# A change to a kernel

A Trainium2 kernel in raw Bass. Each change is traced through the code before it is run; then its result is given, and at the end why.

## The inputs

From the reference program:

~~~python
D_MODEL = 1024
BATCH = 1
SEQ = 512
DEPTH = 1
CHUNK = 64
D_MIX = D_MODEL
HEAD_DIM = 64
N_HEADS_A = 8
N_HEADS_B = 8
D_A = N_HEADS_A * HEAD_DIM
D_B = N_HEADS_B * HEAD_DIM
SG_BLOCK = 128
Q_BLOCK = 128
D_FF = 2816
CONV_W = 3
EPS = 1e-6
D_IN = 2 * D_A + 3 * D_B + N_HEADS_B
D_MIX_2 = D_MODEL
DN_WIDTH = D_MIX_2 // 2
DN_HEAD_K = 128
DN_HEAD_V = 128
DN_HEADS = DN_WIDTH // DN_HEAD_V
CONV_WIDTH = 4
DF_WIDTH = D_MIX_2 - DN_WIDTH
DF_HEAD_QK = 64
DF_HEAD_V = 2 * DF_HEAD_QK
DF_HEADS = DF_WIDTH // DF_HEAD_V
DN_QK = DN_HEADS * DN_HEAD_K
DN_V = DN_HEADS * DN_HEAD_V
DF_QK = DF_HEADS * 2 * DF_HEAD_QK
DF_V = DF_HEADS * DF_HEAD_V
COL_SIZES = (DN_QK, DN_QK, DN_V, DN_V, DN_HEADS, DN_HEADS, DF_QK, DF_QK, DF_V, DF_V)
IN_COLS = sum(COL_SIZES)
COL_OFFSETS = tuple(int(o) for o in np.cumsum(COL_SIZES)[:-1])
_drawn_inputs = setup_inputs
def setup_inputs(seed=0):
    out = dict(first_inputs(seed))
    for name, value in second_inputs(seed + 1).items():
        if name != "x":
            out[name + "_2"] = value
    return out
def setup_inputs(seed=0):
    import zlib
    import numpy as np
    out = dict(_drawn_inputs(seed))
    spreads = {}
    factors = {'norm_mix_g': 2.924,
     'sg_ln_g': 7.09,
     'norm_ffn_g': 4.031,
     'b_conv': 3.631,
     'dn_out_gain_2': 2.917,
     'q_gain_2': 7.882,
     'k_gain_2': 7.853,
     'lambda_q1_2': 6.177,
     'lambda_k1_2': 8.0,
     'df_out_gain_2': 3.71}
    for name, (base, spread) in spreads.items():
        noise = np.random.default_rng([zlib.crc32(name.encode()), seed]).standard_normal(out[name].shape)
        drawn = base * np.exp(spread * noise) if base else spread * noise
        out[name] = __import__('jax').numpy.asarray(drawn.astype(out[name].dtype))
    for name, factor in factors.items():
        out[name] = (out[name] * factor).astype(out[name].dtype)
    return out
~~~

## The kernel

This version passes the check below. Parts that the changes do not touch are left out, as marked.

~~~python
from contextlib import ExitStack
import numpy as np
import concourse.bass as bass
from concourse import mybir
F32 = mybir.dt.float32
F32R = mybir.dt.float32r
ALU = mybir.AluOpType
ACT = mybir.ActivationFunctionType
AX_X = mybir.AxisListType.X
P = 128
T = 512
D = 1024
KC = D // P
NB = T // P
HD = 64
CH = 64
FF = 2816
NFF = FF // P
EPS = 1e-6
NEG = -1e30
LEVELS = 6
# ... lines 22 to 24 left out
U_F = 8
U_QK = 9
U_UA = 17
U_WO = 21
U_UP = 29
U_DN = U_UP + 2 * NFF
U_BA = U_DN + NFF
U_KQV = U_BA + 1
U_DFV = U_KQV + 12
U_DFQK = U_DFV + 4
U_Z = U_DFQK + 8
U_WO2 = U_Z + 8
UNITS = U_WO2 + 8
RING = 4
G_F = 0
G_QK = 1
G_UA = 9
G_WO = 13
G_UP = 21
G_DN = G_UP + 2 * NFF
G_BA = G_DN + KC
G_KQV = G_BA + 1
G_DFQK = G_KQV + 12
G_Z = G_DFQK + 8
G_WO2 = G_Z + 8
# ... lines 50 to 54 left out
C_GMIX, C_GFFN, C_GFIN, C_GN2 = (_cols(KC) for _ in range(4))
C_SGG = _cols(4)
C_FCW = _cols(2 * NFF * 3)
C_FCB = _cols(2 * NFF)
C_DCW = _cols(12 * 4)
C_FB, C_ALOG, C_DTB, C_DNG, C_QG, C_KG, C_DFG = (_cols(1) for _ in range(7))
C_LAM = _cols(4)
NPAR = _at
K_ID, K_ONE, K_HALF, K_CAUSAL, K_GNEG, K_LV = 0, 128, 256, 384, 896, 1024
NCON = K_LV + 128 * LEVELS
MIX1_ORDER = [
    ("qk", 0), ("qk", 1), ("A", 0), ("qk", 2), ("qk", 3),
    ("A", 1), ("qk", 4), ("B", 0), ("qk", 5), ("C", 0),
    ("A", 2), ("qk", 6), ("B", 1), ("qk", 7), ("C", 1),
    ("A", 3), ("u", 0), ("B", 2), ("u", 1), ("C", 2),
# ... lines 70 to 76 stand in the diff
def _prepare(b):
    unit = [("dfqk", 2 * b + n) for n in range(4)]
    return ([("T", b), ("T", b + 1), unit[0]] + _level(b, 0) + _level(b, 1) + [unit[1]] + _level(b, 2)
            + [unit[2]] + _level(b, 3) + [unit[3]] + _level(b, 4) + _level(b, 5) + [("W", b), ("W", b + 1)])
# ... lines 81 to 100 stand in the diff
       ("z", 3), ("z", 4), ("z", 5), ("z", 6), ("z", 7), ("silu", 0)]
    + [("out", t) for t in range(8)]
)
PCOL = [P * i * (i + 1) // 2 for i in range(NB)]
PALL = P * NB * (NB + 1) // 2
def build(nc, x_t, wstream, params, consts, sgw_t, sgb, out_t):
    with ExitStack() as ctx:
        here = [16512]
        def place(name, shape, dt, at=None):
            size = 4 * int(np.prod(shape[1:]))
            if at is None:
                at = here[0]
                here[0] += (size + 31) // 32 * 32
            return nc.alloc_sbuf_tensor_at(name, shape, dt, offset=at)
        def sem(name):
            return ctx.enter_context(nc.semaphore(name))
        X = place("X", [P, KC, T], F32)
        GH = place("GH", [P, KC, T], F32R)
        GL = place("GL", [P, KC, T], F32R)
# ... lines 120 to 122 left out
        CON = place("CON", [P, NCON], F32)
        PAR = place("PAR", [P, NPAR], F32)
        RB = place("RB", [P, T], F32)
        SM = place("SM", [P, 320], F32)
        arena = here[0]
# ... lines 128 to 143 stand in the diff
        YC = place("YC", [P, 2, T], F32, arena + 88 * KB + 4128)
# ... lines 145 to 150 stand in the diff
        EG = place("EG", [P, 4, T], F32, arena + 24 * KB)
        AQK = place("AQK", [P, NB, 4, P], F32, arena + 32 * KB)
        KDEC = place("KDEC", [P, NB, 4, P], F32, arena + 40 * KB)
        TR = arena + 48 * KB
# ... lines 155 to 157 left out
        YM = place("YM", [P, 2, 4, P], F32, TR + 12 * KB)
# ... lines 159 to 161 left out
        R1 = place("R1", [P, T], F32, TR + 5 * KB)
        R2 = place("R2", [P, T], F32, TR + 7 * KB)
        R3 = place("R3", [P, T], F32, TR + 9 * KB)
        BR = place("BR", [P, T], F32, TR + 11 * KB)
# ... lines 166 to 169 left out
        DQ = place("DQ", [P, 4, T], F32, arena + 72 * KB)
        DK = place("DK", [P, 4, T], F32, arena + 80 * KB)
        DV = place("DV", [P, NB, 512], F32, arena + 88 * KB)
        RS = place("RS", [P, T], F32, arena + 96 * KB)
# ... lines 174 to 176 left out
        ST = place("ST", [P, 4, P], F32, arena + 96 * KB)
        SQO = place("SQO", [P, 8, T], F32, TR)
        PS = [ctx.enter_context(nc.psum_tensor(f"bank{b}", [P, 512], F32)) for b in range(8)]
        EPSC = SM[:, 0:4]
        RCOL = SM[:, 4:8]
        MX = SM[:, 8:24].rearrange("p (a b) -> p a b", a=2)
        SU = SM[:, 24:40].rearrange("p (a b) -> p a b", a=2)
        RC = SM[:, 40:56].rearrange("p (a b) -> p a b", a=2)
        LP, LE, NEGLAM = SM[:, 56:58], SM[:, 58:60], SM[:, 60:61]
        EA = SM[:, 61:62]
        S1 = SM[:, 62:64]
# ... lines 188 to 193 stand in the diff
        IDENT, ONES, HALF = (CON[:, c:c + P] for c in (K_ID, K_ONE, K_HALF))
        CAUSAL = CON[:, K_CAUSAL:K_CAUSAL + 512]
        GNEG = CON[:, K_GNEG:K_GNEG + P]
        def level_mask(l):
            return CON[:, K_LV + P * l:K_LV + P * (l + 1)]
        def par(c, n=1, p0=0, p1=P):
            return PAR[p0:p1, c:c + n]
# ... lines 201 to 212 stand in the diff
        v_chain, a_chain = sem("v_chain"), sem("a_chain")
        eps_made = sem("eps_made")
# ... lines 215 to 222 left out
        pt_mm, pt_freed, pv_made, attended = (sem(n) for n in ("pt_mm", "pt_freed", "pv_made", "attended"))
        gate_mm, gated = sem("gate_mm"), sem("gated")
        conv_started, conv_made = sem("conv_started"), sem("conv_made")
        silu_ff, ff_made, ah_made, al_made = (sem(n) for n in ("silu_ff", "ff_made", "ah_made", "al_made"))
        down_done = sem("down_done")
        lam_prod, lam_mm, lam_exp, lam_made = (sem(n) for n in ("lam_prod", "lam_mm", "lam_exp", "lam_made"))
        ba_v, ba_a, rows_ready = sem("ba_v"), sem("ba_a"), sem("rows_ready")
# ... lines 230 to 249 left out
        def bank_of(g):
            return PS[g % 2]
# ... lines 252 to 264 stand in the diff
                    sp.dma_start(RAW[:, 2 * s:2 * s + 2, :],
                                 wstream[bass.ds(2 * i + s, 1)].rearrange("o p (a n) -> p (o a) n", a=2))\
                      .then_inc(w_landed[s], 16)
            for m in range(KC):
                sp.wait_ge(gemm_freed, G_WO2 + m + 1)
                sp.dma_start(out_t[P * m:P * (m + 1), :], X[:, m, :]).then_inc(stored, 16)
            sp.wait_ge(stored, 16 * KC)
        @block.gpsimd
        def _(pool):
            def split(slot, done, unit):
# ... lines 275 to 289 left out
        def _(pe):
            def three(out, w, x, k, first, last, flip=False):
                (wh, wl), (xh, xl) = w, x
                for n, (a, b) in enumerate(((wh, xh), (wh, xl), (wl, xh))):
                    if flip:
                        a, b = b, a
                    mm = pe.matmul(out, a, b, start=(first and n == 0), stop=(last and n == 2))
                return mm
# ... lines 298 to 311 stand in the diff
                    for kk in range(2):
                        k = 2 * (u - u0) + kk
                        pe.wait_ge(gl_made, split0 + k + 1)
                        for b in range(NB):
                            mm = three(PS[banks[b]][:, :], ring(u, kk, 512),
                                       (GH[:, k, P * b:P * (b + 1)], GL[:, k, P * b:P * (b + 1)]),
                                       k, k == 0, k == KC - 1, flip=True)
                    mm.then_inc(unit_done, 1)
            def token_sums(out, src, groups=ONES[:, 0:1]):
                n = groups.shape[1]
                for b in range(NB):
                    mm = pe.matmul(out[:, n * b:n * (b + 1)], src[:, P * b:P * (b + 1)], groups, start=True, stop=True)
                return mm
            def over_rows(out, column):
                for b in range(NB):
                    mm = pe.matmul(out[:, P * b:P * (b + 1)], column(b), IDENT, start=True, stop=True)
                return mm
            def sum_squares(n):
                pe.wait_ge(sq_added, KC * (n + 1))
                token_sums(PS[7], ACC).then_inc(ss_made, 1)
            def spread_rms(n):
                pe.wait_ge(rcol_made, n + 1)
                over_rows(PS[7], lambda b: RCOL[:, b:b + 1].to_broadcast([P, P])).then_inc(rb_mm, 1)
            pe.wait_ge(con_landed, 16)
            product_tokens(U_VB, (2, 3, 4, 5), 0)
            sum_squares(0)
            pe.wait_ge(rms_made, 1)
            spread_rms(0)
# ... lines 340 to 346 stand in the diff
                    pe.wait_ge(ncb_made, h)
                pe.matmul(PS[7][:, :], IDENT[0:8, h:h + 1].to_broadcast([8, P]), FR[0:8, 2, :],
                          start=True, stop=True).then_inc(ncb_mm, 1)
                pe.wait_ge(gemm_freed, G_QK + 2 * (h // 2) + 2)
# ... lines 351 to 377 left out
            def gate(p):
# ... lines 379 to 381 left out
                if p >= 2:
                    pe.wait_ge(gated, p - 1)
                for b in range(NB):
                    for e in range(2):
                        hh = 2 * p + e
                        mm = pe.matmul(PS[p % 2][64 * e:64 * e + 64, P * b:P * (b + 1)],
                                       VA[:, b, 64 * hh:64 * (hh + 1)], SGW[:, hh, :], start=True, stop=True)
# ... lines 389 to 397 stand in the diff
                    turn(n)
                elif what == "C":
# ... lines 400 to 418 stand in the diff
                pe.wait_ge(gemm_freed, G_DN + m - 1)
                for c in range(NFF):
                    n = NFF * m + c
# ... lines 422 to 424 left out
                    if m == 0:
                        pe.wait_ge(al_made, c + 1)
                    mm = three(bank_of(G_DN + m)[:, :], ring(u, n % 8), (AH[:, c, :], AL[:, c, :]), c, c == 0, c == NFF - 1)
                    if n % 8 == 7:
# ... lines 429 to 439 stand in the diff
            def rows_to_columns():
                pe.wait_ge(rows_ready, 1)
# ... lines 442 to 579 left out
            def spread_out(t):
# ... lines 581 to 583 left out
                over_rows(PS[(2, 3, 5)[t % 3]], lambda b: OC[:, t, b:b + 1].to_broadcast([P, P])).then_inc(o_bc, 1)
            for what, n in MIX2_ORDER:
# ... lines 586 to 599 stand in the diff
                elif what == "l2b":
                    spread_norm(n)
                elif what == "dfqk":
                    if n >= 1:
# ... lines 604 to 610 stand in the diff
                    token_major(n)
                elif what == "Y":
# ... lines 613 to 628 left out
                elif what == "C":
                    df_attend(n)
# ... lines 631 to 652 stand in the diff
                if KC * n + k >= 1:
                    act.wait_ge(sq_added, KC * n + k)
                act.activation(SQ[:, 0, :], X[:, k, :], ACT.Square).then_inc(sq_made, 1)
            def root(n):
                act.wait_ge(ss_made, n + 1)
                act.activation(RCOL, PS[7][:, 0:NB], ACT.Sqrt, scale=1.0 / D, bias=EPSC[:, 0:1])\
                   .then_inc(rms_made, 1)
# ... lines 660 to 671 stand in the diff
            for b in range(NB):
                act.activation(VB[:, b, :], PS[2 + b][:, :], ACT.Copy, scale=RCOL[:, b:b + 1]).then_inc(vb_freed, 1)
            act.wait_ge(unit_done, U_VA + 4)
            for b, bank in enumerate((6, 7, 0, 1)):
                act.activation(VA[:, b, :], PS[bank][:, :], ACT.Gelu, scale=RCOL[:, b:b + 1]).then_inc(va_freed, 1)
# ... lines 677 to 686 left out
            for what, h in MIX1_ORDER:
                if what == "A":
# ... lines 689 to 692 left out
                    for i in range(NB):
# ... lines 694 to 698 left out
                        act.activation(P1[:, h % 2, PCOL[i]:PCOL[i] + w], PS[2 + s % 2][:, 0:w], ACT.Exp,
                                       scale=-1.0, bias=MX[:, h % 2, i:i + 1], accum_out=SU[:, h % 2, i:i + 1])\
                           .then_inc(exp_made, 1)
                elif what == "B":
                    if h >= 1:
                        act.wait_ge(pv_made, h)
                    for i in range(NB):
                        n = NB * h + i
                        act.wait_ge(pt_mm, n + 1)
                        act.activation(PT1[:, 0:i + 1, P * i:P * (i + 1)],
                                       PS[4 + n % 2][:, 0:P * (i + 1)].rearrange("p (j c) -> p j c", c=P),
                                       ACT.Copy).then_inc(pt_freed, 1)
                elif what == "gelu":
# ... lines 712 to 730 stand in the diff
                    act.wait_ge(gemm_freed, 2 * t + (G_UP + gv + 1))
                    act.activation(YC[:, gv, :], AB[:, gv, 2:T + 2], ACT.Identity,
                                   scale=PAR[:, bass.ds(6 * t + (C_FCW + 3 * gv + 2), 1)],
                                   bias=PAR[:, bass.ds(2 * t + (C_FCB + gv), 1)]).then_inc(conv_started, 1)
                act.wait_ge(conv_made, 2 * t + 1)
                act.activation(YC[:, 0, :], YC[:, 0, :], ACT.Silu).then_inc(silu_ff, 1)
                act.wait_ge(ff_made, t + 1)
                act.activation(AH[:, bass.ds(t, 1), :], YC[:, 0:1, :], ACT.Copy).then_inc(ah_made, 1)
            feed_forward(0)
# ... lines 740 to 774 stand in the diff
                                   scale=par(C_DCW + 4 * n + 3)).then_inc(cv_a, 1)
                    act.wait_ge(cv_v, n + 1)
                    act.activation(tile_of(n), tile_of(n), ACT.Silu).then_inc(cv_s, 1)
                elif what == "cols":
                    for h in range(4):
# ... lines 780 to 786 stand in the diff
                           .then_inc(dfv_freed, 1)
                elif what == "l2s":
# ... lines 789 to 791 left out
                    act.activation(SQ2[:, n % 2, :], tile_of(n), ACT.Square).then_inc(l2_sq, 1)
                elif what == "l2r":
                    act.wait_ge(l2_mm, 4 * n + 4)
                    act.activation(L2C[:, 4 * n:4 * n + 4, :],
                                   PS[5][:, 16 * n:16 * n + 16].rearrange("p (t b) -> p t b", b=NB), ACT.Sqrt,
                                   scale=1.0 if n == 0 else 128.0,
                                   bias=EPSC[:, 0:1] if n == 0 else EPSC[:, 1:2]).then_inc(l2_rt, 1)
# ... lines 799 to 867 left out
                if what == "A":
                    for i in range(NB):
# ... lines 870 to 876 left out
                        for c in range(2):
# ... lines 878 to 880 left out
                            act.activation(dst, PS[2 + c][:, 0:w], ACT.Exp, scale=-1.0,
                                           bias=MX[:, n % 2, 2 * i + c:2 * i + c + 1],
                                           accum_out=SU[:, n % 2, 2 * i + c:2 * i + c + 1]).then_inc(dexp, 1)
        @block.vector
        def _(dve):
            chain = [0]
            def then(ins):
                chain[0] += 1
                ins.then_inc(v_chain, 1)
                dve.wait_ge(v_chain, chain[0])
            for c, v in enumerate((EPS, 128 * EPS, 64 * EPS, 1.0)):
                dve.memset(EPSC[:, c:c + 1], v).then_inc(eps_made, 1)
            dve.wait_ge(par_landed, 16)
            dve.wait_ge(con_landed, 16)
            def low(src, k, n, gain=None):
                dve.wait_ge(gh_made, KC * n + k + 1)
# ... lines 897 to 903 stand in the diff
                if k == 0:
                    if n:
                        dve.wait_ge(ss_made, n)
                    dve.tensor_copy(ACC, SQ[:, 0, :]).then_inc(sq_added, 1)
                else:
                    dve.wait_ge(sq_added, KC * n + k)
                    dve.tensor_tensor(ACC, ACC, SQ[:, 0, :], ALU.add).then_inc(sq_added, 1)
            def invert_rms(n):
                dve.wait_ge(rms_made, n + 1)
                dve.reciprocal(RCOL, RCOL).then_inc(rcol_made, 1)
                dve.wait_ge(rb_ready, n + 1)
            def evacuate(g, unit, out, rows=P):
                dve.wait_ge(unit_done, unit + 1)
# ... lines 917 to 927 stand in the diff
            dve.wait_ge(va_freed, 4)
            then(dve.tensor_reduce(LNS, groups, AX_X, ALU.add))
            then(dve.tensor_scalar(LNS, LNS, 1.0 / HD, None, ALU.mult))
            dve.tensor_tensor(groups, groups, over_group(LNS), ALU.subtract).then_inc(ln_centered, 1)
            evacuate(G_F, U_F, FR[0:8, 0, :], 8)
            dve.tensor_scalar(FR[0:8, 0, :], FR[0:8, 0, :], par(C_FB, 1, 0, 8), None, ALU.add).then_inc(f_made, 1)
# ... lines 934 to 963 left out
            for what, n in MIX1_ORDER:
# ... lines 965 to 987 left out
                elif what == "C" and n % 2 == 1:
                    dve.wait_ge(pv_made, n + 1)
                    dve.tensor_copy(MT[:, 4 + n // 2, :], PS[6][:, :]).then_inc(attended, 1)
                elif what == "gate":
                    dve.wait_ge(gate_mm, n + 1)
                    dve.wait_ge(gelu_made, n + 1)
                    then(dve.scalar_tensor_tensor(heads(SQV[:, n, :]), heads(PS[n % 2][:, :]), par(C_SGG + n),
# ... lines 995 to 1009 stand in the diff
            with dve.Fori(0, NFF) as t:
                for gv in range(2):
                    dve.wait_ge(unit_done, 2 * t + (U_UP + gv + 1))
# ... lines 1013 to 1026 left out
                dve.tensor_tensor(YC[:, 0, :], YC[:, 0, :], YC[:, 1, :], ALU.mult).then_inc(ff_made, 1)
                dve.wait_ge(ff_made, t + 1)
                dve.wait_ge(ah_made, t + 1)
# ... lines 1030 to 1035 stand in the diff
                else:
# ... lines 1037 to 1073 stand in the diff
                return col.unsqueeze(2).to_broadcast([P, 4, P])
            def block_inputs(b):
                s = b % 2
                A, B, C = (heads(PS[n + 3 * s][:, :]) for n in (2, 3, 4))
# ... lines 1078 to 1133 left out
            for what, n in MIX2_ORDER:
                if what == "lam":
# ... lines 1136 to 1138 left out
                    dve.scalar_tensor_tensor(NEGLAM, LE[:, 1:2], -LAMBDA_INIT, LE[:, 0:1],
                                             ALU.add, ALU.subtract).then_inc(lam_made, 1)
                    dve.tensor_scalar(par(C_DFG), par(C_DFG), 1.0 - LAMBDA_INIT, None, ALU.mult)\
                       .then_inc(lam_made, 1)
# ... lines 1143 to 1150 stand in the diff
                    for j in (2, 1, 0):
                        tap = dve.scalar_tensor_tensor(tile_of(n), CB[:, n % 2, j:T + j], par(C_DCW + 4 * n + j),
                                                       tile_of(n), ALU.mult, ALU.add)
# ... lines 1154 to 1159 stand in the diff
                       .then_inc(cols_made, 1)
                elif what == "l2r":
                    dve.wait_ge(l2_rt, n + 1)
                    dve.reciprocal(L2C[:, 4 * n:4 * n + 4, :], L2C[:, 4 * n:4 * n + 4, :]).then_inc(l2_rc, 1)
# ... lines 1164 to 1186 left out
                elif what == "scan":
# ... lines 1188 to 1194 left out
                    for h in range(4):
                        last = dve.scalar_tensor_tensor(ST[:, h, :], ST[:, h, :],
# ... lines 1197 to 1201 left out
                elif what == "out":
                    o = (QT, DQ)[n // 4][:, n % 4, :]
                    if n == 0:
                        dve.wait_ge(o_rt, 1)
                        dve.reciprocal(OC, OC).then_inc(o_rc, 1)
                    dve.wait_ge(silu_z, n + 1)
                    then(dve.scalar_tensor_tensor(o, o, par(C_DNG if n < 4 else C_DFG), ZT[:, n, :],
                                                  ALU.mult, ALU.mult))
# ... lines 1210 to 1219 stand in the diff
def _constants():
    con = np.zeros((P, NCON), np.float32)
# ... lines 1222 to 1284 left out
def kernel(**inputs):
# ... lines 1286 to 1297 left out
    args = [nc.dram_tensor(name, a.shape, F32, kind="ExternalInput").ap() for name, a in arrays.items()]
    args.append(nc.dram_tensor("out_t", (D, T), F32, kind="ExternalOutput").ap())
# ... lines 1300 to 1302 left out
~~~

## The check

Each version is built for the chip and then run in the instruction-level simulator with its race detector on. The run must end, and the outputs must be finite and agree with the reference within bounds. A version can fail by a data race, a semaphore race, a deadlock, NaN or inf, wrong values, a read of memory that it has not written, or a refusal by the build. The simulator fills memory that was never written with NaN and refuses most reads of bytes that still belong to an earlier tile. The race detector takes semaphore waits and drains, with what follows from them, as order. Queue order serves between TensorE's matmuls and transposes, except in the row-tile case below; on another engine it does not order a compute instruction's write after an earlier compute instruction's read, whatever the distance. It also counts as data races, when nothing orders them, two engines on one PSUM bank and 32-partition quadrant, reads included; two matmuls from different row tiles of one tiling mode into one bank and quadrant; and two Pool instructions in which different Q7 cores both read or both write the same 16 partitions, the cores being counted from each operand's start partition. A wait on an engine's compute instruction covers its earlier compute instructions. Most reads of SBUF or PSUM bytes last written under another tensor's name are refused, padding included.

## Change 1, to the kernel above

~~~diff
--- before.py
+++ after.py
@@ -70,7 +70,9 @@
     ("A", 4), ("u", 2), ("B", 3), ("u", 3), ("C", 3), ("gelu", 0),
     ("A", 5), ("gate", 0), ("B", 4), ("gate", 1), ("C", 4),
     ("A", 6), ("gate", 2), ("B", 5), ("gate", 3), ("C", 5),
-    ("A", 7), ("B", 6), ("C", 6), ("B", 7), ("C", 7),
+    ("split", 0), ("split", 1), ("split", 2), ("split", 3),
+    ("A", 7), ("split", 4), ("B", 6), ("split", 5), ("split", 6), ("C", 6), ("wo", 0), ("B", 7), ("wo", 1), ("C", 7),
+    ("split", 7),
 ]
 def _level(b, l):
     return [(what, (x, l)) for what in ("Y", "Z", "X") if l or what != "Z" for x in (b, b + 1)]
@@ -81,20 +83,24 @@
 def step(b, l):
     return (b // 2) * 2 * LEVELS + 2 * l + b % 2
 def _projections():
-    order = []
+    order = [("ba", 0)]
     for t in range(12):
         order.append(("kqv", t))
-        if t == 1:
+        if t == 0:
+            order.append(("lam", 0))
+        if 1 <= t <= 3:
+            order.append(("rows", t - 1))
+        if t == 5:
             order.append(("cols", 0))
-        if t >= 5:
-            order.append(("l2b", t - 5))
-        if 1 <= t <= 8:
-            order.append(("l2s", t - 1))
-        if t in (4, 8):
+        if t in (6, 10):
             order.append(("l2r", t // 4 - 1))
-    return order + [("l2b", 7), ("dfv", 0)]
+        if t >= 7:
+            order.append(("l2b", t - 7))
+        if 2 <= t <= 9:
+            order.append(("l2s", t - 2))
+    return order + [("l2b", 5), ("l2b", 6), ("l2b", 7), ("dfv", 0)]
 MIX2_ORDER = (
-    [("lam", 0), ("ba", 0)] + _projections() + _prepare(0) + _prepare(2)
+    _projections() + _prepare(0) + _prepare(2)
     + [("A", 0), ("scan", 0), ("scan", 1), ("A", 1), ("scan", 2), ("B", 0), ("scan", 3), ("C", 0),
        ("A", 2), ("scan", 4), ("B", 1), ("scan", 5), ("C", 1), ("scan", 6),
        ("A", 3), ("scan", 7), ("B", 2), ("z", 0), ("C", 2), ("z", 1), ("B", 3), ("z", 2), ("C", 3),
@@ -128,16 +134,18 @@
         KB = 1024
         MT = place("MT", [P, 8, T], F32, arena)
         KT1 = place("KT1", [P, 4, T], F32, arena + 16 * KB)
-        VA = place("VA", [P, NB, 512], F32, arena + 24 * KB)
-        VB = place("VB", [P, NB, 512], F32, arena + 32 * KB)
-        P1 = place("P1", [P, 2, PALL], F32, arena + 40 * KB)
-        PT1 = place("PT1", [P, NB, T], F32, arena + 50 * KB)
-        NCB = place("NCB", [P, 2, T], F32, arena + 58 * KB)
-        NCD = place("NCD", [P, 2, T], F32, arena + 62 * KB)
-        SGW = place("SGW", [P, 8, P], F32, arena + 66 * KB)
-        SGB = place("SGB", [P, 4, P], F32, arena + 70 * KB)
-        FR = place("FR", [P, 3, T], F32, arena + 72 * KB)
+        VB = place("VB", [P, NB, 512], F32, arena + 24 * KB)
+        P1 = place("P1", [P, 2, PALL], F32, arena + 32 * KB)
+        PT1 = place("PT1", [P, NB, T], F32, arena + 42 * KB)
+        NCB = place("NCB", [P, 2, T], F32, arena + 50 * KB)
+        NCD = place("NCD", [P, 2, T], F32, arena + 54 * KB)
+        FR = place("FR", [P, 3, T], F32, arena + 58 * KB)
+        SGW = place("SGW", [P, 8, P], F32, arena + 64 * KB)
+        SGB = place("SGB", [P, 4, P], F32, arena + 68 * KB)
+        VA = place("VA", [P, NB, 512], F32, arena + 70 * KB)
         SQV = place("SQV", [P, NB, 512], F32, arena + 78 * KB)
+        MH = place("MH", [P, KC, T], F32R, arena + 64 * KB)
+        ML = place("ML", [P, KC, T], F32R, arena + 80 * KB)
         AH = place("AH", [P, NFF, T], F32R, arena)
         AL = place("AL", [P, NFF, T], F32R, arena + 44 * KB)
         AB = place("AB", [P, 2, T + 2], F32, arena + 88 * KB)
@@ -145,6 +153,7 @@
         SQ = place("SQ", [P, 2, T], F32, arena + 96 * KB + 96)
         ACC = SQ[:, 1, :]
         assert arena + 100 * KB + 96 <= 229368, arena
+        SQB, ACCB = YC[:, 0, :], YC[:, 1, :]
         KT = place("KT", [P, 4, T], F32, arena)
         QT = place("QT", [P, 4, T], F32, arena + 8 * KB)
         VT = place("VT", [P, 4, T], F32, arena + 16 * KB)
@@ -188,6 +197,8 @@
         LNS, LNV = SM[:, 64:96], SM[:, 96:128]
         COLS = SM[:, 128:192].rearrange("p (b q h) -> p b q h", b=NB, q=4)
         MXA = SM[:, 192:200]
+        R1C, SS2C = SM[:, 272:276], SM[:, 276:280]
+        GG = SM[:, 280:288]
         L2C = SM[:, 200:232].rearrange("p (t b) -> p t b", b=NB)
         OC = SM[:, 232:264].rearrange("p (t b) -> p t b", b=NB)
         QNC = SM[:, 264:272].rearrange("p (b h) -> p b h", h=2)
@@ -201,12 +212,15 @@
         def heads(ap):
             return ap.rearrange("p (h c) -> p h c", h=4)
         x_landed = [sem(f"x_landed{k}") for k in range(KC)]
-        par_landed, con_landed = sem("par_landed"), sem("con_landed")
+        par_landed, con_landed, masks_landed = sem("par_landed"), sem("con_landed"), sem("masks_landed")
         sg_landed = sem("sg_landed")
         w_landed = [sem("w_landed0"), sem("w_landed1")]
         hi_made, unit_split, unit_done = sem("hi_made"), sem("unit_split"), sem("unit_done")
         stored = sem("stored")
         sq_made, sq_added, ss_made = sem("sq_made"), sem("sq_added"), sem("ss_made")
+        sqb_made, sqb_added, gg_made = sem("sqb_made"), sem("sqb_added"), sem("gg_made")
+        r1_root, r1_made, r1_mm, ms_made = sem("r1_root"), sem("r1_made"), sem("r1_mm"), sem("ms_made")
+        mh_made, ml_made = sem("mh_made"), sem("ml_made")
         rms_made, rcol_made, rb_mm, rb_ready = sem("rms_made"), sem("rcol_made"), sem("rb_mm"), sem("rb_ready")
         gh_made, gl_made, x_updated = sem("gh_made"), sem("gl_made"), sem("x_updated")
         gemm_freed = sem("gemm_freed")
@@ -252,13 +266,18 @@
         block = ctx.enter_context(nc.Block())
         @block.sync
         def _(sp):
-            for k in range(KC):
-                sp.dma_start(X[:, k, :], x_t[P * k:P * (k + 1), :]).then_inc(x_landed[k], 16)
             def load(pair, slot):
                 sp.dma_start(RAW[:, 2 * slot:2 * slot + 2, :],
                              wstream[pair].rearrange("p (a n) -> p a n", a=2)).then_inc(w_landed[slot], 16)
+            def load_x(k):
+                sp.dma_start(X[:, k, :], x_t[P * k:P * (k + 1), :]).then_inc(x_landed[k], 16)
+            load_x(0)
             load(0, 0)
+            for k in range(1, 4):
+                load_x(k)
             load(1, 1)
+            for k in range(4, KC):
+                load_x(k)
             with sp.Fori(1, UNITS // 4) as i:
                 for s in range(2):
                     sp.wait_ge(unit_split, 4 * i + (2 * s - 2))
@@ -298,14 +317,15 @@
             def ring(u, blk, n=P):
                 s = u % RING
                 return HI[:, s, n * blk:n * (blk + 1)], LO[:, s, n * blk:n * (blk + 1)]
-            def product(u, g, split0):
+            def product(u, g, made, m0, high=GH, low=GL, ks=range(KC)):
                 pe.wait_ge(unit_split, u + 1)
                 if g >= 2:
                     pe.wait_ge(gemm_freed, g - 1)
-                for k in range(KC):
-                    pe.wait_ge(gl_made, split0 + k + 1)
-                    mm = three(bank_of(g)[:, :], ring(u, k), (GH[:, k, :], GL[:, k, :]), k, k == 0, k == KC - 1)
-                mm.then_inc(unit_done, 1)
+                for k in ks:
+                    pe.wait_ge(made, m0 + k + 1)
+                    mm = three(bank_of(g)[:, :], ring(u, k), (high[:, k, :], low[:, k, :]), k, k == 0, k == KC - 1)
+                if k == KC - 1:
+                    mm.then_inc(unit_done, 1)
             def product_tokens(u0, banks, split0):
                 for u in range(u0, u0 + 4):
                     pe.wait_ge(unit_split, u + 1)
@@ -340,7 +360,7 @@
             pe.wait_ge(rb_ready, 1)
             product_tokens(U_VA, (6, 7, 0, 1), 0)
             pe.wait_ge(va_freed, 4)
-            product(U_F, G_F, 0)
+            product(U_F, G_F, gl_made, 0)
             def scores(h):
                 pe.wait_ge(negc_ready, 1)
                 if h >= 1:
@@ -389,9 +409,9 @@
                 mm.then_inc(gate_mm, 1)
             for what, n in MIX1_ORDER:
                 if what == "qk":
-                    product(U_QK + n, G_QK + n, 0)
+                    product(U_QK + n, G_QK + n, gl_made, 0)
                 elif what == "u":
-                    product(U_UA + n, G_UA + n, 0)
+                    product(U_UA + n, G_UA + n, gl_made, 0)
                 elif what == "A":
                     scores(n)
                 elif what == "B":
@@ -400,19 +420,23 @@
                     attend(n)
                 elif what == "gate":
                     gate(n)
-            pe.wait_ge(gated, 4)
+                elif what == "wo":
+                    pe.wait_ge(gated, 4)
+                    product(U_WO + n, G_WO + n, ml_made, 0, MH, ML, range(KC - 1))
             for m in range(KC):
-                product(U_WO + m, G_WO + m, KC)
+                product(U_WO + m, G_WO + m, ml_made, 0, MH, ML, range(KC - 1 if m < 2 else 0, KC))
+            product(U_UP, G_UP, gl_made, KC)
             sum_squares(1)
+            product(U_UP + 1, G_UP + 1, gl_made, KC)
             spread_rms(1)
-            with pe.Fori(0, NFF // 2) as i:
+            for q in (2, 3):
+                product(U_UP + q, G_UP + q, gl_made, KC)
+            with pe.Fori(1, NFF // 2) as i:
                 for q in range(4):
                     u, g = U_UP + q, G_UP + q
                     pe.wait_ge(unit_split, 4 * i + (u + 1))
                     pe.wait_ge(gemm_freed, 4 * i + (g - 1))
                     for k in range(KC):
-                        if q == 0:
-                            pe.wait_ge(gl_made, 2 * KC + k + 1)
                         mm = three(bank_of(g)[:, :], ring(u, k), (GH[:, k, :], GL[:, k, :]), k, k == 0, k == KC - 1)
                     mm.then_inc(unit_done, 1)
             for m in range(KC):
@@ -429,11 +453,6 @@
                         mm.then_inc(unit_done, 1)
                     elif c == NFF - 1:
                         mm.then_inc(down_done, 1)
-            sum_squares(2)
-            spread_rms(2)
-            pe.wait_ge(rb_ready, 3)
-            sum_squares(3)
-            spread_rms(3)
             def lam():
                 pe.wait_ge(lam_prod, 1)
                 pe.matmul(PS[2][:, 0:2], ONES[0:64, :], LP[0:64, :], start=True, stop=True).then_inc(lam_mm, 1)
@@ -586,14 +605,22 @@
                 if what == "lam":
                     lam()
                 elif what == "ba":
-                    product(U_BA, G_BA, 3 * KC)
+                    product(U_BA, G_BA, gl_made, 2 * KC)
+                    sum_squares(2)
+                    pe.wait_ge(sqb_added, KC)
+                    token_sums(PS[7][:, NB:2 * NB], ACCB).then_inc(ss_made, 1)
                 elif what == "kqv":
-                    product(U_KQV + n, G_KQV + n, 3 * KC)
+                    product(U_KQV + n, G_KQV + n, gl_made, 2 * KC)
+                    if n == 0:
+                        spread_rms(2)
+                        pe.wait_ge(r1_made, 1)
+                        over_rows(PS[6], lambda b: R1C[:, b:b + 1].to_broadcast([P, P])).then_inc(r1_mm, 1)
                 elif what == "cols":
                     rows_to_columns()
                 elif what == "dfv":
                     pe.wait_ge(gemm_freed, G_DFQK)
-                    product_tokens(U_DFV, (6, 7, 0, 1), 3 * KC)
+                    pe.wait_ge(x_updated, KC)
+                    product_tokens(U_DFV, (6, 7, 0, 1), 2 * KC)
                     pe.wait_ge(dfv_freed, 4)
                 elif what == "l2s":
                     head_sums(n)
@@ -604,7 +631,7 @@
                         qk_sums(n - 1)
                     if n >= 2:
                         pe.wait_ge(qn_made, n - 1)
-                    product(U_DFQK + n, G_DFQK + n, 3 * KC)
+                    product(U_DFQK + n, G_DFQK + n, gl_made, 2 * KC)
                     if n >= 1:
                         spread_qk(n - 1)
                 elif what == "T":
@@ -631,22 +658,18 @@
                 elif what == "z":
                     if n == 0:
                         pe.wait_ge(qn_made, 8)
-                    product(U_Z + n, G_Z + n, 3 * KC)
+                    product(U_Z + n, G_Z + n, gl_made, 2 * KC)
                 elif what == "out":
                     if n == 0:
                         for t in range(8):
                             out_sums(t)
                     spread_out(n)
             for m in range(KC):
-                product(U_WO2 + m, G_WO2 + m, 4 * KC)
+                product(U_WO2 + m, G_WO2 + m, gl_made, 3 * KC)
         @block.scalar
         def _(act):
             act.dma_start(PAR[:, :], params).then_inc(par_landed, 16)
-            act.dma_start(CON[:, :], consts).then_inc(con_landed, 16)
-            act.dma_start(SGW[:, :, :], sgw_t).then_inc(sg_landed, 16)
-            for e in range(2):
-                act.dma_start(SGB[64 * e:64 * e + 64, :, :],
-                              sgb[:, e, :].unsqueeze(0).to_broadcast([64, 4, P])).then_inc(sg_landed, 16)
+            act.dma_start(CON[:, 0:K_CAUSAL], consts[:, 0:K_CAUSAL]).then_inc(con_landed, 16)
             act.wait_ge(par_landed, 16)
             act.wait_ge(eps_made, 4)
             def square_tile(n, k):
@@ -660,12 +683,17 @@
                 act.wait_ge(rb_mm, n + 1)
                 act.activation(RB[:, :], PS[7][:, :], ACT.Copy).then_inc(rb_ready, 1)
             def high(src, k, gain=None):
-                act.activation(GH[:, k, :], src, ACT.Copy, scale=1.0 if gain is None else par(gain + k))\
+                act.activation(GH[:, k, :], src, ACT.Copy, scale=1.0 if gain is None else gain)\
                    .then_inc(gh_made, 1)
             for k in range(KC):
                 act.wait_ge(x_landed[k], 16)
-                high(X[:, k, :], k, C_GMIX)
+                high(X[:, k, :], k, par(C_GMIX + k))
                 square_tile(0, k)
+            act.dma_start(CON[:, K_CAUSAL:NCON], consts[:, K_CAUSAL:NCON]).then_inc(masks_landed, 16)
+            act.dma_start(SGW[:, :, :], sgw_t).then_inc(sg_landed, 16)
+            for e in range(2):
+                act.dma_start(SGB[64 * e:64 * e + 64, :, :],
+                              sgb[:, e, :].unsqueeze(0).to_broadcast([64, 4, P])).then_inc(sg_landed, 16)
             root(0)
             act.wait_ge(rcol_made, 1)
             act.wait_ge(unit_done, U_VB + 4)
@@ -712,19 +740,16 @@
                     for p in range(4):
                         act.wait_ge(gemm_freed, G_UA + p + 1)
                         act.activation(MT[:, p, :], MT[:, p, :], ACT.Gelu).then_inc(gelu_made, 1)
-            act.wait_ge(unit_done, U_WO)
-            for k in range(KC):
-                if k < 4:
-                    act.wait_ge(gated, k + 1)
-                else:
-                    act.wait_ge(attended, k - 3)
-                high(MT[:, k, :], k)
+                elif what == "split":
+                    if h < 4:
+                        act.wait_ge(gated, 4)
+                    else:
+                        act.wait_ge(attended, h - 3)
+                    act.activation(MH[:, h, :], MT[:, h, :], ACT.Copy).then_inc(mh_made, 1)
             for m in range(KC):
                 act.wait_ge(gemm_freed, G_WO + m + 1)
+                high(X[:, m, :], m, par(C_GFFN + m))
                 square_tile(1, m)
-            act.wait_ge(unit_done, U_UP)
-            for k in range(KC):
-                high(X[:, k, :], k, C_GFFN)
             root(1)
             def feed_forward(t):
                 for gv in range(2):
@@ -740,35 +765,43 @@
             with act.Fori(1, NFF) as t:
                 act.wait_ge(al_made, t)
                 feed_forward(t)
+            act.wait_ge(gg_made, 1)
+            act.wait_ge(al_made, NFF)
             for m in range(KC):
                 act.wait_ge(gemm_freed, G_DN + m + 1)
+                high(X[:, m, :], m, GG[:, m:m + 1])
                 square_tile(2, m)
-            root(2)
-            for k in range(KC):
-                act.wait_ge(x_updated, k + 1)
-                high(X[:, k, :], k, C_GN2)
-                square_tile(3, k)
-            root(3)
-            def rows():
-                act.activation(EA[0:4, :], par(C_ALOG, 1, 0, 4), ACT.Exp).then_inc(ba_a, 1)
-                act.wait_ge(ba_v, 1)
-                act.activation(R2[0:4, :], R1[0:4, :], ACT.Abs).then_inc(ba_a, 1)
-                act.wait_ge(ba_a, 2)
-                act.activation(R2[0:4, :], R2[0:4, :], ACT.Exp, scale=-1.0).then_inc(ba_a, 1)
-                act.wait_ge(ba_a, 3)
-                act.activation(R2[0:4, :], R2[0:4, :], ACT.Ln, bias=EPSC[0:4, 3:4]).then_inc(ba_a, 1)
-                act.activation(R3[32:36, :], BR[32:36, :], ACT.Exp, scale=-1.0).then_inc(ba_a, 1)
-                act.wait_ge(ba_v, 3)
-                act.activation(R3[32:36, :], RS[0:4, :], ACT.Exp).then_inc(ba_a, 1)
-                act.activation(RS[96:100, :], R1[0:4, :], ACT.Exp).then_inc(ba_a, 1)
+                if m:
+                    act.wait_ge(sqb_added, m)
+                act.activation(SQB, X[:, m, :], ACT.Square, scale=par(C_GFIN + m)).then_inc(sqb_made, 1)
+            act.wait_ge(ss_made, 3)
+            act.activation(R1C, PS[7][:, 0:NB], ACT.Sqrt, scale=1.0 / D, bias=EPSC[:, 0:1]).then_inc(r1_root, 1)
+            act.wait_ge(ms_made, 1)
+            act.activation(RCOL, SS2C, ACT.Sqrt, scale=1.0 / D, bias=EPSC[:, 0:1]).then_inc(rms_made, 1)
+            act.wait_ge(rb_mm, 3)
+            act.activation(RB[:, :], PS[7][:, :], ACT.Copy).then_inc(rb_ready, 1)
+            def rows(stage):
+                if stage == 0:
+                    act.activation(EA[0:4, :], par(C_ALOG, 1, 0, 4), ACT.Exp).then_inc(ba_a, 1)
+                    act.wait_ge(ba_v, 1)
+                    act.activation(R2[0:4, :], R1[0:4, :], ACT.Abs).then_inc(ba_a, 1)
+                    act.wait_ge(ba_a, 2)
+                    act.activation(R2[0:4, :], R2[0:4, :], ACT.Exp, scale=-1.0).then_inc(ba_a, 1)
+                    act.wait_ge(ba_a, 3)
+                    act.activation(R2[0:4, :], R2[0:4, :], ACT.Ln, bias=EPSC[0:4, 3:4]).then_inc(ba_a, 1)
+                    act.activation(R3[32:36, :], BR[32:36, :], ACT.Exp, scale=-1.0).then_inc(ba_a, 1)
+                elif stage == 1:
+                    act.wait_ge(ba_v, 3)
+                    act.activation(R3[32:36, :], RS[0:4, :], ACT.Exp).then_inc(ba_a, 1)
+                    act.activation(RS[96:100, :], R1[0:4, :], ACT.Exp).then_inc(ba_a, 1)
             def tile_of(t):
                 return (KT, QT, VT)[t // 4][:, t % 4, :]
             for what, n in MIX2_ORDER:
                 if what == "lam":
                     act.wait_ge(lam_mm, 1)
                     act.activation(LE, PS[2][:, 0:2], ACT.Exp).then_inc(lam_exp, 1)
-                elif what == "ba":
-                    rows()
+                elif what == "rows":
+                    rows(n)
                 elif what == "kqv":
                     act.wait_ge(gemm_freed, G_KQV + n + 1)
                     act.activation(tile_of(n), CB[:, n % 2, 3:T + 3], ACT.Copy,
@@ -780,7 +813,7 @@
                         act.wait_ge(gcb_mm, h + 1)
                         act.activation(EG[:, h, :], PS[2 + h % 2][:, :], ACT.Copy).then_inc(gcb_made, 1)
                 elif what == "dfv":
-                    act.wait_ge(rcol_made, 4)
+                    act.wait_ge(rcol_made, 3)
                     act.wait_ge(unit_done, U_DFV + 4)
                     for b, bank in enumerate((6, 7, 0, 1)):
                         act.activation(DV[:, b, :], PS[bank][:, :], ACT.Copy, scale=RCOL[:, b:b + 1])\
@@ -897,7 +930,7 @@
                 if gain is None:
                     dve.tensor_tensor(GL[:, k, :], src, GH[:, k, :].bitcast(F32), ALU.subtract).then_inc(gl_made, 1)
                 else:
-                    dve.scalar_tensor_tensor(GL[:, k, :], src, par(gain + k), GH[:, k, :].bitcast(F32),
+                    dve.scalar_tensor_tensor(GL[:, k, :], src, gain, GH[:, k, :].bitcast(F32),
                                              ALU.mult, ALU.subtract).then_inc(gl_made, 1)
             def add_square(n, k):
                 dve.wait_ge(sq_made, KC * n + k + 1)
@@ -917,11 +950,12 @@
                 dve.tensor_tensor(out, bank_of(g)[0:rows, :], RB[0:rows, :], ALU.mult).then_inc(gemm_freed, 1)
                 dve.wait_ge(gemm_freed, g + 1)
             for k in range(KC):
-                low(X[:, k, :], k, 0, C_GMIX)
+                low(X[:, k, :], k, 0, par(C_GMIX + k))
                 add_square(0, k)
+            invert_rms(0)
+            dve.wait_ge(masks_landed, 16)
             dve.wait_ge(sg_landed, 48)
             dve.memset(SGW[64:128, :, 0:64], 0.0).then_inc(sgw_masked, 1)
-            invert_rms(0)
             groups = VA[:, :, :].rearrange("p b (h d) -> p (b h) d", d=HD)
             def over_group(col):
                 return col.unsqueeze(2).to_broadcast([P, 32, HD])
@@ -995,15 +1029,16 @@
                                                   SGB[:, n, :].unsqueeze(1).to_broadcast([P, 4, P]),
                                                   ALU.mult, ALU.add))
                     dve.tensor_tensor(MT[:, n, :], MT[:, n, :], SQV[:, n, :], ALU.mult).then_inc(gated, 1)
-            for k in range(KC):
-                low(MT[:, k, :], k, 1)
+                elif what == "split":
+                    dve.wait_ge(mh_made, n + 1)
+                    dve.tensor_tensor(ML[:, n, :], MT[:, n, :], MH[:, n, :].bitcast(F32), ALU.subtract)\
+                       .then_inc(ml_made, 1)
             for m in range(KC):
                 dve.wait_ge(unit_done, U_WO + m + 1)
                 dve.tensor_tensor(X[:, m, :], X[:, m, :], bank_of(G_WO + m)[:, :], ALU.add).then_inc(gemm_freed, 1)
                 dve.wait_ge(gemm_freed, G_WO + m + 1)
+                low(X[:, m, :], m, 1, par(C_GFFN + m))
                 add_square(1, m)
-            for k in range(KC):
-                low(X[:, k, :], k, 2, C_GFFN)
             invert_rms(1)
             then(dve.memset(AB[:, :, 0:2], 0.0))
             c0 = chain[0]
@@ -1030,6 +1065,8 @@
                 dve.tensor_tensor(AL[:, bass.ds(t, 1), :], YC[:, 0:1, :], AH[:, bass.ds(t, 1), :].bitcast(F32),
                                   ALU.subtract).then_inc(al_made, 1)
             chain[0] += 2 * NFF
+            dve.tensor_tensor(GG, par(C_GFIN, KC), par(C_GN2, KC), ALU.mult).then_inc(gg_made, 1)
+            dve.wait_ge(gg_made, 1)
             for m in range(KC):
                 if m in (3, 7):
                     dve.wait_ge(unit_done, U_DN + 11 * (m + 1) // 4)
@@ -1037,37 +1074,49 @@
                     dve.wait_ge(down_done, m + 1 - m // 4)
                 dve.tensor_tensor(X[:, m, :], X[:, m, :], bank_of(G_DN + m)[:, :], ALU.add).then_inc(gemm_freed, 1)
                 dve.wait_ge(gemm_freed, G_DN + m + 1)
+                low(X[:, m, :], m, 2, GG[:, m:m + 1])
                 add_square(2, m)
-            invert_rms(2)
-            for k in range(KC):
-                dve.scalar_tensor_tensor(X[:, k, :], X[:, k, :], par(C_GFIN + k), RB[:, :],
-                                         ALU.mult, ALU.mult).then_inc(x_updated, 1)
-            for k in range(KC):
-                low(X[:, k, :], k, 3, C_GN2)
-                add_square(3, k)
-            invert_rms(3)
-            def rows():
-                dve.tensor_scalar(R1[0:4, :], BR[0:4, :], par(C_DTB, 1, 0, 4), None, ALU.add).then_inc(ba_v, 1)
-                then(dve.memset(RS[:, :], 0.0))
-                dve.wait_ge(ba_a, 4)
-                dve.wait_ge(ba_v, 1)
-                then(dve.tensor_scalar(R1[0:4, :], R1[0:4, :], 0.0, None, ALU.max))
-                then(dve.tensor_tensor(R1[0:4, :], R1[0:4, :], R2[0:4, :], ALU.add))
-                then(dve.tensor_scalar(R1[0:4, :], R1[0:4, :], EA[0:4, :], -1.0, ALU.mult, ALU.mult))
-                for c in range(T // CH):
-                    last = dve.tensor_tensor_scan(RS[0:4, CH * c:CH * (c + 1)], ONES[0:4, 0:CH],
-                                                  R1[0:4, CH * c:CH * (c + 1)], 0.0, ALU.mult, ALU.add)
-                then(last)
-                dve.wait_ge(ba_a, 5)
-                then(dve.tensor_scalar(R3[32:36, :], R3[32:36, :], 1.0, None, ALU.add))
-                dve.reciprocal(RS[32:36, :], R3[32:36, :]).then_inc(ba_v, 1)
-                rows_by_chunk = RS[0:4, :].rearrange("p (c n) -> p c n", n=CH)
-                dve.tensor_tensor(R1[0:4, :].rearrange("p (c n) -> p c n", n=CH),
-                                  rows_by_chunk[:, :, CH - 1:CH].to_broadcast([4, T // CH, CH]),
-                                  rows_by_chunk, ALU.subtract).then_inc(ba_v, 1)
-                dve.wait_ge(ba_a, 7)
-                dve.wait_ge(ba_v, 3)
-                dve.tensor_tensor(RS[64:68, :], R3[32:36, :], RS[32:36, :], ALU.mult).then_inc(rows_ready, 1)
+                dve.wait_ge(sqb_made, m + 1)
+                if m == 0:
+                    dve.tensor_copy(ACCB, SQB).then_inc(sqb_added, 1)
+                else:
+                    dve.wait_ge(sqb_added, m)
+                    dve.tensor_tensor(ACCB, ACCB, SQB, ALU.add).then_inc(sqb_added, 1)
+            dve.wait_ge(r1_root, 1)
+            dve.reciprocal(R1C, R1C).then_inc(r1_made, 1)
+            dve.wait_ge(r1_made, 1)
+            dve.wait_ge(ss_made, 4)
+            then(dve.tensor_tensor(SS2C, PS[7][:, NB:2 * NB], R1C, ALU.mult))
+            dve.tensor_tensor(SS2C, SS2C, R1C, ALU.mult).then_inc(ms_made, 1)
+            dve.wait_ge(rms_made, 3)
+            then(dve.reciprocal(RCOL, RCOL))
+            dve.tensor_tensor(RCOL, RCOL, R1C, ALU.mult).then_inc(rcol_made, 1)
+            dve.wait_ge(rb_ready, 3)
+            def rows(stage):
+                if stage == 0:
+                    dve.tensor_scalar(R1[0:4, :], BR[0:4, :], par(C_DTB, 1, 0, 4), None, ALU.add).then_inc(ba_v, 1)
+                    then(dve.memset(RS[:, :], 0.0))
+                elif stage == 1:
+                    dve.wait_ge(ba_a, 4)
+                    dve.wait_ge(ba_v, 1)
+                    then(dve.tensor_scalar(R1[0:4, :], R1[0:4, :], 0.0, None, ALU.max))
+                    then(dve.tensor_tensor(R1[0:4, :], R1[0:4, :], R2[0:4, :], ALU.add))
+                    then(dve.tensor_scalar(R1[0:4, :], R1[0:4, :], EA[0:4, :], -1.0, ALU.mult, ALU.mult))
+                    for c in range(T // CH):
+                        last = dve.tensor_tensor_scan(RS[0:4, CH * c:CH * (c + 1)], ONES[0:4, 0:CH],
+                                                      R1[0:4, CH * c:CH * (c + 1)], 0.0, ALU.mult, ALU.add)
+                    then(last)
+                    dve.wait_ge(ba_a, 5)
+                    then(dve.tensor_scalar(R3[32:36, :], R3[32:36, :], 1.0, None, ALU.add))
+                    dve.reciprocal(RS[32:36, :], R3[32:36, :]).then_inc(ba_v, 1)
+                    rows_by_chunk = RS[0:4, :].rearrange("p (c n) -> p c n", n=CH)
+                    dve.tensor_tensor(R1[0:4, :].rearrange("p (c n) -> p c n", n=CH),
+                                      rows_by_chunk[:, :, CH - 1:CH].to_broadcast([4, T // CH, CH]),
+                                      rows_by_chunk, ALU.subtract).then_inc(ba_v, 1)
+                else:
+                    dve.wait_ge(ba_a, 7)
+                    dve.wait_ge(ba_v, 3)
+                    dve.tensor_tensor(RS[64:68, :], R3[32:36, :], RS[32:36, :], ALU.mult).then_inc(rows_ready, 1)
             def tile_of(t):
                 return (KT, QT, VT)[t // 4][:, t % 4, :]
             def over_head(col):
@@ -1143,8 +1192,9 @@
                     dve.wait_ge(lam_made, 2)
                 elif what == "ba":
                     evacuate(G_BA, U_BA, BR[0:36, :], 36)
-                    rows()
                     then(dve.memset(CB[:, :, 0:3], 0.0))
+                elif what == "rows":
+                    rows(n)
                 elif what == "kqv":
                     evacuate(G_KQV + n, U_KQV + n, CB[:, n % 2, 3:T + 3])
                     dve.wait_ge(cv_a, n + 1)
@@ -1154,6 +1204,11 @@
                         if j:
                             then(tap)
                     tap.then_inc(cv_v, 1)
+                    if n == 0:
+                        dve.wait_ge(r1_mm, 1)
+                        for k in range(KC):
+                            dve.scalar_tensor_tensor(X[:, k, :], X[:, k, :], par(C_GFIN + k), PS[6][:, :],
+                                                     ALU.mult, ALU.mult).then_inc(x_updated, 1)
                 elif what == "cols":
                     dve.wait_ge(cols_mm, 1)
                     dve.tensor_copy(COLS, PS[4][:, :].rearrange("p (b q r) -> p b q r", b=NB, q=4)[:, :, :, 0:4])\
@@ -1210,10 +1265,10 @@
                     dve.wait_ge(o_bc, n + 1)
                     dve.tensor_tensor(o, o, PS[(2, 3, 5)[n % 3]][:, :], ALU.mult).then_inc(o_made, 1)
                     if n:
-                        low((QT, DQ)[(n - 1) // 4][:, (n - 1) % 4, :], n - 1, 4)
+                        low((QT, DQ)[(n - 1) // 4][:, (n - 1) % 4, :], n - 1, 3)
                     if n == 7:
                         dve.wait_ge(o_made, 8)
-                        low(o, 7, 4)
+                        low(o, 7, 3)
             for m in range(KC):
                 dve.wait_ge(unit_done, U_WO2 + m + 1)
                 dve.tensor_tensor(X[:, m, :], X[:, m, :], bank_of(G_WO2 + m)[:, :], ALU.add).then_inc(gemm_freed, 1)
~~~

### Trace

1. Hunks in diff order.
 - `MIX1_ORDER` gains `split` 0..7 and `wo` 0..1.
 - `_projections` now begins with `ba`, puts `lam` after kqv 0, adds `rows` stages, and shifts `cols`, `l2r`, `l2b` and `l2s`.
 - The arena is repacked. MH is at 64K..80K and ML at 80K..96K over SGW, SGB, VA and SQV.
 - SQB and ACCB name the halves of YC. R1C, SS2C and GG take SM columns 272..288.
 - New semaphores: masks_landed, sqb_*, gg_made, r1_*, ms_made, mh_made, ml_made.
 - SP interleaves the X and weight loads.
 - PE `product` takes operands and a k range. `wo` 0 and 1 start early, and UP units 0..3 are peeled out of the loop.
 - The third and fourth norms merge. PS[7] columns 0:4 and 4:8 hold two sums, and PS[6] holds the r1 spread.
 - ACT delays the masks and SGW/SGB DMAs, and makes GH inside the WO and down loops.
 - DVE follows suit, and the gl/gh bases fall from 3·KC and 4·KC to 2·KC and 3·KC.

2. Arena packing. VB 24–32K, P1 32–42K (2·1280·4 = 10240 B), PT1 42–50K, NCB 50–54K, NCD 54–58K, FR 58–64K, SGW 64–68K, SGB 68–70K, VA 70–78K, SQV 78–86K. These are disjoint. ML ends at 96K and SQ begins at 96K+96, so they do not meet. The SM columns end at 288 of 320, past QNC at 272.

3. Can MH or ML overwrite live VA, SGW or SQV? ACT runs `act.wait_ge(gated, 4)` before `MH[:, 0..3]`. The fourth `gated` follows the DVE reads of SGB and SQV, and those follow `gate_mm` 4, after PE read VA and SGW. MH 4..7 comes later on ACT. DVE writes ML only after `dve.wait_ge(mh_made, n + 1)`, which carries the same order back to its own SQV reads. Safe.

4. Split order. `attended` rises at C1, C3, C5 and C7. Splits 4, 5, 6 and 7 need 1, 2, 3 and 4. Split 6 is listed before C6, after C5, and split 7 after C7. All three engines walk one list, so no cycle arises here.

5. Early `wo`. `product(U_WO, 13, ..., range(7))` goes to bank 1, and `wo` 1 to bank 0. Gates used PS[p % 2], covered by `pe.wait_ge(gated, 4)`. The waits gemm_freed ≥ 12 and ≥ 13 cover g = 11 and 12. The printed lines put the scores in PS[2..3], B in PS[4..5], attention in PS[6] and the row spread in PS[7], so the open groups in banks 0 and 1 are not cleared. The resumed call has k = 7, start False, stop True, and increments unit_done once. The gl counts 8, 16 and 24 match the new bases.

6. GH reuse at WO. ACT `high(X[:, m, :], m, par(C_GFFN + m))` follows gemm_freed 13+m+1, hence unit_done past the U products that read GH. GL is written after gh_made. UP 0 needs gemm_freed 20 (g = 0..19), and UP 1 needs 21, all of WO. `spread_rms(1)` precedes UP 2, whose wait of 22 needs DVE's first trip, which needs rb_ready 2, already provided. The Fori from 1 keeps the same unit numbers. No hang found.

7. Delayed masks. PE's early use is ONES and IDENT, columns 0..383, under con_landed. DVE waits masks_landed after `invert_rms(0)`. ACT issues those DMAs before root(0), so the wait can be met.

8. YC reuse. ACT overwrites YC[:, 0] as SQB after `act.wait_ge(al_made, NFF)`, after the last DVE read and, through ah_made, after its own read. ACCB's first write follows DVE's wait on ff_made. For m = 0 DVE copies, and for m = 1..7 it adds behind `sqb_added`; ACT waits sqb_added m before rewriting SQB. Closed.

9. Merged norm arithmetic. R1C = 1/sqrt(sum X²/D+eps). SS2C = sum((gfin X)²)·r1², then RCOL = r2·r1. GH holds X·gfin·gn2, so the evacuation by RB gives the second norm, and X·gfin·PS[6] gives the residual. Algebraically right.

10. PS[7] in `ba`. PE runs `sum_squares(2)`, whose last matmul into PS[7][:, 0:4] raises ss_made to 3. It then runs `pe.wait_ge(sqb_added, KC)` and `token_sums(PS[7][:, NB:2 * NB], ACCB).then_inc(ss_made, 1)`. ACT runs `act.wait_ge(ss_made, 3)` and then `act.activation(R1C, PS[7][:, 0:NB], ACT.Sqrt, ...)`. Is there an order between the second sums and that read?
 - ACT before PE: PE's only new wait is sqb_added 8. DVE gives that after sqb_made 8, which ACT posted before its ss_made wait, so before the Sqrt. No edge runs from the Sqrt to PE.
 - PE before ACT: ACT accepts 3, not 4. No edge runs from the second sums to ACT.
 - Columns 0:4 and 4:8 lie in one 2 KiB bank, and both accesses span all 128 partitions, so all four quadrants are shared. The Trainium skill's PSUM page says a TensorE write against a ScalarE read of one bank and quadrant collides even in disjoint columns, and tells authors to guard by bank. Nothing guards this pair: a PSUM race.

11. DVE's side of the same bank: it waits r1_root 1 and ss_made 4 before reading columns 4:8, so that read is ordered after both. `spread_rms(2)` into PS[7] waits rcol_made 3, after DVE's read and ACT's. Only the pair in step 10 stands open.

12. Liveness past that point. kqv 0 (g = 74) needs gemm_freed 73, the whole down loop. Then rcol_made 3, rb_mm 3 and rb_ready 3 follow without DVE needing anything later. PS[6] is read by DVE after r1_mm, and dfv reuses bank 6 only after `pe.wait_ge(x_updated, KC)`. RS at 96K..98K overlaps ACCB's last 32 bytes and SQ, yet its memset follows ss_made 4 and rb_ready 3. `lam` after kqv 0 uses PS[2], evacuated by ACT. The stages of `rows` keep the ba_a and ba_v counts in order.

13. Weighing. No build refusal, unwritten read or deadlock appears earlier in the printed lines. The unordered ACT read of PS[7] against PE's second `token_sums` exists on every schedule, since no wait chain joins them. The forecast is that the race detector reports a PSUM bank conflict on PS[7] at the merged norm.

Verdict before the run: it fails with a data race (chance of passing: 5 in 100).

### Result

The version failed with a data race.

~~~text
PsumBankConflict: PSUM bank conflict (core 0): Activation READ(bank7) and the earlier PE WRITE(bank7) both use PSUM bank 7, partitions 0-31, and nothing orders them: the earlier instruction is PE instruction #2512 and engine Activation is only synchronized with PE instructions through #2508.
Prior Instruction I-2411 :  PE Matmult out=[dt.float32@bank7_set+7:[[512, 128], [1, 1]]] in=[dt.float32@CON_55_set+128:[[1792, 128], [1, 1]], dt.float32@YC_76_set+896:[[1024, 128], [1, 128]]] start_tensor_calc=True stop_tensor_calc=True tile_size=(128, 128) tile_position=(0, 0)  update:S[ss_made]++1
Current Instruction I-5282 : ACT Activation wait:S[ss_made]>=3 out=[dt.float32@SM_58_set+272:[[320, 128], [1, 4]]] in=[dt.float32@bank7_set:[[512, 128], [1, 4]], dt.float32@SM_58_set:[[320, 128], [1, 1]], 0.0009765625, 0] func=ActivationFunctionType.Sqrt  update:S[r1_root]++1
~~~

## Trying a fix

Step 10 found this fault: the message's bank7 read is the Activation Sqrt at `ss_made` 3, and the PE write is the `ACCB` sums. `act.wait_ge(ss_made, 3)` must count both increments, as DVE's wait for 4 does.

~~~diff
--- before.py
+++ after.py
@@ -775,5 +775,5 @@
                     act.wait_ge(sqb_added, m)
                 act.activation(SQB, X[:, m, :], ACT.Square, scale=par(C_GFIN + m)).then_inc(sqb_made, 1)
-            act.wait_ge(ss_made, 3)
+            act.wait_ge(ss_made, 4)
             act.activation(R1C, PS[7][:, 0:NB], ACT.Sqrt, scale=1.0 / D, bias=EPSC[:, 0:1]).then_inc(r1_root, 1)
             act.wait_ge(ms_made, 1)
~~~

Waiting for 4 puts the Sqrt after both PE writes of bank 7. PE's second sums need only `sqb_added` 8, fed by squares that ACT issued earlier, so no cycle forms. DVE reads the bank after `r1_root`, and the next PE write waits for `rcol_made` 3. The arithmetic is unchanged. The remaining risk is a later fault that this stop hid, likely in left-out lines of the reordered second mixer. Chance of passing: 88 in 100.

The patched version passed the check.

The run confirms that the wait for 4 orders both sums before the Sqrt, in the simulator; the patched version was not run on a chip. It cures the fault and gives up the overlap of the Sqrt with the second sums. The forecast's "need only `sqb_added` 8" leaves out what stands before the second sums on PE, the "ba" product and the wait for `sq_added` 24 in `sum_squares(2)`. Those had to pass for the count of 3 too, so its conclusion that no cycle forms holds. Its doubt about left-out lines was a guess, marked likely.

## Why change 1 failed

The rule is in the check and in the skill's PSUM page: a bank and quadrant count as one, whichever columns are used. That page measured TensorE-write against ScalarE-read collisions even at disjoint columns: error 1004 and mostly wrong reads. A chip is exposed whenever the two overlap in time; this pair was not run on one.

Before the change PE reached `sum_squares(3)` only after `pe.wait_ge(rb_ready, 3)`, which ACT raised after its Sqrt.

The trace in hindsight. The forecast was right. Step 10 decided it, and step 11 rightly cleared DVE's read.

One false detail, in step 7: "ONES and IDENT, columns 0..383". `K_ID` is 0 and `K_ONE` is 128, so those two fill columns 0 to 255; 0 to 383 is what the first constants DMA brings, HALF included. The conclusion there is unaffected.

Step 5's bank claims lean partly on left-out lines; step 12's stage counts can be recounted in the printed diff. The failing run does not settle all the doubts of steps 2 to 9; the pass of the patched version, which keeps all those lines, does so for the simulator only.

To carry over. When two sums are packed into different columns of one PSUM bank, check that the first reader waits for the last matmul into that bank, or that the later matmuls wait for the reader; a semaphore count that covers only the reader's own columns is not enough.
